# A change to a kernel

A Trainium2 kernel in raw Bass. Each change is traced through the code before it is run; then its result is given, and at the end why.

## The inputs

From the reference program:

~~~python
D_MODEL = 1024
BATCH = 1
SEQ = 256
DEPTH = 4
CHUNK = 64
Q_BLOCK = 128
N_MIXERS = 3
RMS_EPS = 1e-6
NEG_INF = -1e30
SB_HEADS = 16
SB_HEAD_DIM = 64
MLA_HEADS = 16
MLA_NOPE = 64
MLA_ROPE = 32
MLA_V = 64
MLA_Q_RANK = 384
MLA_KV_RANK = 256
ROPE_THETA = 10000.0
SWA_Q_HEADS = 16
SWA_KV_HEADS = 4
SWA_HEAD_DIM = 64
SWA_WINDOW = 128
SWA_WINDOW_CHUNKS = SWA_WINDOW // CHUNK
SWA_KEYS = SWA_WINDOW_CHUNKS * CHUNK
REL_BUCKETS = 32
REL_MAX_DIST = 128
FFN_HIDDEN = -(-8 * D_MODEL // (3 * 256)) * 256
N_SB = (DEPTH + 2) // 3
N_MLA = (DEPTH + 1) // 3
N_SWA = DEPTH // 3
kernel_name = 'interleaved_stickbreak_mla_swa_sink_trunk'
_drawn_inputs = setup_inputs
def setup_inputs(seed: int = 0) -> dict:
    key = jax.random.key(seed)
    ks = iter(jax.random.split(key, 32))
    def w(shape, fan_in):
        return jax.random.normal(next(ks), shape, jnp.float32) * fan_in ** -0.5
    def gain(shape):
        return 1.0 + 0.02 * jax.random.normal(next(ks), shape, jnp.float32)
    def small(shape, s=0.02):
        return s * jax.random.normal(next(ks), shape, jnp.float32)
    D = D_MODEL
    swa_qkv_w = (SWA_Q_HEADS + 2 * SWA_KV_HEADS) * SWA_HEAD_DIM
    return {
        'x': jax.random.normal(next(ks), (BATCH, SEQ, D), jnp.float32),
        'attn_norm': gain((DEPTH, D)),
        'ffn_norm': gain((DEPTH, D)),
        'final_norm': gain((D,)),
        'rel_bias': small((REL_BUCKETS, SWA_Q_HEADS), 0.5),
        'sb_w_qkv': w((N_SB, D, 3 * SB_HEADS * SB_HEAD_DIM), D),
        'sb_w_o': w((N_SB, SB_HEADS * SB_HEAD_DIM, D), SB_HEADS * SB_HEAD_DIM),
        'mla_w_down': w((N_MLA, D, MLA_Q_RANK + MLA_KV_RANK + MLA_ROPE), D),
        'mla_q_norm': gain((N_MLA, MLA_Q_RANK)),
        'mla_kv_norm': gain((N_MLA, MLA_KV_RANK)),
        'mla_w_uq': w((N_MLA, MLA_Q_RANK, MLA_HEADS * (MLA_NOPE + MLA_ROPE)), MLA_Q_RANK),
        'mla_w_ukv': w((N_MLA, MLA_KV_RANK, MLA_HEADS * (MLA_NOPE + MLA_V)), MLA_KV_RANK),
        'mla_w_o': w((N_MLA, MLA_HEADS * MLA_V, D), MLA_HEADS * MLA_V),
        'swa_w_qkv': w((N_SWA, D, swa_qkv_w), D),
        'swa_b_qkv': small((N_SWA, swa_qkv_w)),
        'swa_sinks': small((N_SWA, SWA_Q_HEADS), 0.5),
        'swa_w_o': w((N_SWA, SWA_Q_HEADS * SWA_HEAD_DIM, D), SWA_Q_HEADS * SWA_HEAD_DIM),
        'swa_b_o': small((N_SWA, D)),
        'ffn_w_gate': w((DEPTH, D, FFN_HIDDEN), D),
        'ffn_w_up': w((DEPTH, D, FFN_HIDDEN), D),
        'ffn_w_down': w((DEPTH, FFN_HIDDEN, D), FFN_HIDDEN),
    }
def setup_inputs(seed=0):
    import zlib
    import numpy as np
    out = dict(_drawn_inputs(seed))
    spreads = {}
    factors = {'final_norm': 9.047,
     'mla_q_norm': 8.0,
     'mla_kv_norm': 8.0,
     'swa_b_qkv': 21.956,
     'swa_sinks': 64.0,
     'swa_b_o': 22.312,
     'rel_bias': 6.766}
    for name, (base, spread) in spreads.items():
        noise = np.random.default_rng([zlib.crc32(name.encode()), seed]).standard_normal(out[name].shape)
        drawn = base * np.exp(spread * noise) if base else spread * noise
        out[name] = __import__('jax').numpy.asarray(drawn.astype(out[name].dtype))
    for name, factor in factors.items():
        out[name] = (out[name] * factor).astype(out[name].dtype)
    return out
~~~

## The kernel

This version passes the check below. Parts that the changes do not touch are left out, as marked.

~~~python
import math
from collections import namedtuple
from contextlib import ExitStack
import numpy as np
import concourse.bass as bass
from concourse import mybir
FP32 = mybir.dt.float32
FP32R = mybir.dt.float32r
BF16 = mybir.dt.bfloat16
ALU = mybir.AluOpType
ACT = mybir.ActivationFunctionType
AX_X = mybir.AxisListType.X
P = 128
D = 1024
SEQ = 256
DEPTH = 4
CHUNK = 64
HEADS = 16
HD = 64
KT = D // P
PAIRS = KT // 2
PAIRS_OF_HEADS = HEADS // 2
FFN = -(-8 * D // (3 * 256)) * 256
FFN_CHUNKS = FFN // 256
FFN_T = FFN // P
Q_RANK, KV_RANK, ROPE = 384, 256, 32
QR_T, KVR_T = Q_RANK // P, KV_RANK // P
EPS = 1e-6
NEG = -1e30
SB_SCALE = HD ** -0.5
MLA_SCALE = (HD + ROPE) ** -0.5
SWA_SCALE = HD ** -0.5
REL = 191
REL_BUCKETS = 32
SB_V_BANKS = ((4, 5), (2, 3))
KV_TILE, ROT_TILE, Q_TILE = 0, 2, 3
MLA_DOWN_BANKS = (4, 5, 3)
MLA_V_BANKS = (0, 2, 3, 1)
MLA_Q_BANKS = (0, 2, 3, 1, 0, 1, 6, 0)
SWA_BANKS = (4, 5, 3, 3, 2)
SWA_UNIT = (0, 1, 3, 4, 5)
GATE_BANKS, UP_BANKS, DOWN_BANKS, OUT_LAST_BANK = (0, 2), (4, 6), (2, 3), 3
GROUPS = 8
UNIT = 16 * P
RAW_SLOTS = 3
SPLIT_SLOTS = 3
SB_UNITS, MLA_UNITS, SWA_UNITS, FFN_UNITS = 16, 12, 10, 3 * FFN_CHUNKS
DOWN_UNIT = 2 * FFN_CHUNKS
MIXER_UNITS = [SB_UNITS, MLA_UNITS, SWA_UNITS, SB_UNITS]
MIXER_BASE = [sum(MIXER_UNITS[:i]) + i * FFN_UNITS for i in range(DEPTH)]
FFN_BASE = [MIXER_BASE[i] + MIXER_UNITS[i] for i in range(DEPTH)]
UNITS = FFN_BASE[-1] + FFN_UNITS
NORMS = 2 * DEPTH + 1
WARM_UP = 6
PIECES = [(u, c * UNIT // n, (c + 1) * UNIT // n) for u, n in enumerate((4, 4, 2)) for c in range(n)]
SHARED = 8 * HEADS * SEQ + 8 * D + 20 * SEQ
TOKEN_SUMS = [3 if n == 4 else 2 if n in (0, 6) else 0 for n in range(NORMS)]
DOWN_EVENTS = sorted([(FFN_T * (t + 1), 0, t) for t in range(KT)] + [(16 * (j + 1), 1, j) for j in range(FFN_CHUNKS)])
C_IDENT, C_NEGTRI, C_NEGONE, C_ONE, C_KSUM = (i * P for i in range(5))
C_QROPE = 5 * P
C_KROPE = C_QROPE + 256
C_ONEHOT = C_KROPE + 256
C_TABLE = C_ONEHOT + 192
C_SBMASK = C_TABLE
C_MLAMASK = C_SBMASK + 384
C_ALLNEG = C_MLAMASK + 384
C_WIDTH = C_ALLNEG + CHUNK
MASKS = C_WIDTH - C_TABLE
G_NORM = 0
G_CQ = G_NORM + 8 * NORMS
G_BQK = G_CQ + 6
G_BO = G_BQK + 10
G_SINK = G_BO + 8
G_WIDTH = G_SINK + GROUPS
def trunk(nc, w, x_in, consts, gains, bv, rel_rows, rel_scratch, out):
    ctx = ExitStack()
    with ctx:
        def sb(name, shape, dt=FP32):
            return ctx.enter_context(nc.sbuf_tensor(name, shape, dt))
        def sem(name):
            return ctx.enter_context(nc.semaphore(name))
        raw = [sb(f"raw{i}", [P, UNIT]) for i in range(RAW_SLOTS)]
        w_hi = [sb(f"w_hi{i}", [P, UNIT], FP32R) for i in range(SPLIT_SLOTS)]
        w_lo = [sb(f"w_lo{i}", [P, UNIT], FP32R) for i in range(SPLIT_SLOTS)]
        x = sb("x", [P, KT, SEQ])
        x_split = sb("x_split", [P, KT, 2, SEQ], FP32R)
        x_hi, x_lo = x_split[:, :, 0, :], x_split[:, :, 1, :]
        shared = -(-nc.sbuf_base // 32) * 32
        sb("shared", [P, SHARED // 4])
        def placed(name, shape, dt, at):
            return nc.alloc_sbuf_tensor_at(name, shape, dt, offset=shared + at)
        q_all = placed("q_all", [P, HEADS, SEQ], FP32, 0)
# ... lines 93 to 96 left out
        hid_split = placed("hid_split", [P, FFN_T, 2, SEQ], FP32R, 0)
# ... lines 98 to 105 left out
        scratch = sb("scratch", [P, 6 * 512])
# ... lines 107 to 116 left out
        ss = sb("ss", [P, 2, SEQ])
        RW = 514
# ... lines 119 to 124 left out
        small = sb("small", [P, 4, 16])
        two_banks = [ctx.enter_context(nc.psum_tensor(f"banks{i}", [P, 1024], FP32)) for i in range(4)]
        bank = [two_banks[i // 2][:, 512 * (i % 2):512 * (i % 2) + 512] for i in range(8)]
        ident = table[:, C_IDENT:C_IDENT + P]
        ones = table[:, C_ONE:C_ONE + P]
# ... lines 130 to 133 left out
        def pair(b):
            return bank[b][:, :].rearrange("p (a s) -> p a s", a=2)
# ... lines 136 to 147 left out
        def ffn_buf(c, i):
            return tok(buf(3 * (c % 2) + i, 512))
        def buf(i, n):
            return scratch[:, i * n:(i + 1) * n]
        def both(t):
            return t.unsqueeze(1).to_broadcast([P, 2, SEQ])
        def out_pair(j):
            return x[:, 2 * j:2 * j + 2, :]
        late_squares = (ss[:, 1, :], rope_k[:, :])
        last_squares = scratch[:, 5 * 512:5 * 512 + SEQ]
        def own(h):
            return slice(HD * h, HD * h + HD)
        def others(h):
            return own(1 - h)
        def head_blocks(v):
            return v.rearrange("p (h b q) -> p h b q", h=2, b=2)
# ... lines 164 to 168 left out
        def window_weights(g):
            return q_all[:, 8 + 2 * (g % 4):10 + 2 * (g % 4), :].rearrange("p a s -> p (a s)")
        def gain(n, k):
            return vec[:, G_NORM + 8 * n + k:G_NORM + 8 * n + k + 1]
        raw_loaded = [sem(f"raw_loaded{i}") for i in range(RAW_SLOTS)]
        hi_done = sem("hi_done")
        lo_done = sem("lo_done")
        unit_used = sem("unit_used")
        act_step = sem("act_step")
# ... lines 178 to 190 left out
        neg_tri_done = sem("neg_tri_done")
        cast_done = sem("cast_done")
        lut_summed = sem("lut_summed")
        lut_copied = sem("lut_copied")
        lut_stored = sem("lut_stored")
        rel_loaded = sem("rel_loaded")
        squared = sem("squared")
        two_squared = sem("two_squared")
        scaled = sem("scaled")
        out_ready = sem("out_ready")
        out_stored = sem("out_stored")
        def signals(tag, names):
            return namedtuple(f"Signals_{tag}", names)(*(sem(f"{n}_{tag}") for n in names.split()))
        norm = signals("norm", "six x_new hi lo ss sums ms guess rstd")
        latent = signals("lat", "c_new hi lo ss sums ms guess rstd")
# ... lines 206 to 214 left out
        def w_tile(slot, t, n=P):
            return w_hi[slot][:, t * n:(t + 1) * n], w_lo[slot][:, t * n:(t + 1) * n]
        block = ctx.enter_context(nc.Block())
        @block.sync
        def _(sp):
            def piece(i):
                u, first, last = PIECES[i]
                sp.dma_start(raw[u][:, first:last], w[u, :, first:last]).then_inc(piece_loaded[i], 16)
            sp.dma_start(x[:, 0:4, :], x_in[:, 0:4, :]).then_inc(x_loaded[0], 16)
            for i in range(4):
                piece(i)
            sp.dma_start(x[:, 4:8, :], x_in[:, 4:8, :]).then_inc(x_loaded[1], 16)
            for i in range(4, 8):
                piece(i)
            sp.dma_start(table[:, 0:C_KSUM], consts[:, 0:C_KSUM]).then_inc(one_loaded, 16)
            for i in range(8, 10):
                piece(i)
            with sp.Fori(0, UNITS // RAW_SLOTS - 1) as turn:
                for s in range(RAW_SLOTS):
                    sp.wait_ge(lo_done, turn * RAW_SLOTS + (s + 1))
                    sp.dma_start(raw[s][:, :], w[turn * RAW_SLOTS + (RAW_SLOTS + s), :, :]).then_inc(raw_loaded[s], 16)
            for j in range(PAIRS):
                sp.wait_ge(out_ready, j + 1)
                sp.dma_start(out[:, 2 * j:2 * j + 2, :], out_pair(j)).then_inc(out_stored, 16)
            sp.wait_ge(out_stored, 16 * PAIRS)
        @block.gpsimd
        def _(pool):
            steps = [0]
            def step(ins):
                steps[0] += 1
                ins.then_inc(pool_step, 1)
                pool.wait_ge(pool_step, steps[0])
            def masks():
                pool.wait_ge(one_loaded, 16)
                pool.tensor_copy(ident_b[:, :], ident).then_inc(cast_done, 1)
                pool.wait_ge(masks_loaded, 16)
                pool.tensor_copy(mask_b[:, :], scratch[:, 0:MASKS]).then_inc(cast_done, 1)
            def model_squares(n):
                tiles = KT if n < NORMS - 1 else KT - 1
                for k in range(tiles):
                    if n % 2 and k >= 6:
                        pool.wait_ge(two_squared, n // 2 * 2 + k - 5)
                        dst = sq_sum if k == 6 else ss[:, 0, :]
                        ins = pool.tensor_tensor(dst[:, :], sq_sum[:, :], late_squares[k - 6], ALU.add)
                        if k == 6:
                            step(ins)
                        else:
                            ins.then_inc(norm.ss, 1)
                        continue
                    if n == 0:
                        pool.wait_ge(x_loaded[k // 4], 16)
                    elif n < NORMS - 1:
                        pool.wait_ge(norm.lo, 8 * n + (KT if n % 2 and k >= 4 else k + 1))
                    else:
                        pool.wait_ge(norm.x_new, 8 * (n - 1) + k + 1)
                    dst = sq_sum if k == 0 else sq
                    step(pool.tensor_tensor(dst[:, :], x[:, k, :], x[:, k, :], ALU.mult))
                    if k == tiles - 1:
                        pool.tensor_tensor(ss[:, 0, :], sq_sum[:, :], sq[:, :], ALU.add).then_inc(norm.ss, 1)
                    elif k:
                        step(pool.tensor_tensor(sq_sum[:, :], sq_sum[:, :], sq[:, :], ALU.add))
                    if n == NORMS - 1:
                        pool.tensor_scalar(x[:, k, :], x[:, k, :], gain(n, k), 1.0, ALU.mult,
                                           ALU.mult).then_inc(scaled, 1)
            def ffn_products(i):
                f, past = ffn, FFN_CHUNKS * i
                for c in range(FFN_CHUNKS):
                    gate, value = ffn_buf(c, 1), ffn_buf(c, 2)
                    pool.wait_ge(f.silu, past + c + 1)
                    pool.tensor_tensor(gate, gate, both(rstd[:, 0:SEQ]), ALU.mult).then_inc(f.scaled, 1)
                    pool.wait_ge(f.scaled, past + c + 1)
                    pool.wait_ge(f.u_new, past + c + 1)
                    pool.tensor_tensor(value, gate, value, ALU.mult).then_inc(f.hid, 1)
            def latent_squares():
# ... lines 289 to 350 left out
                    latent_squares()
                    mla_products()
                elif i == 2:
                    swa_products()
                model_squares(2 * i + 1)
                ffn_products(i)
            model_squares(NORMS - 1)
        @block.scalar
        def _(act):
            steps = [0]
            def step(ins):
                steps[0] += 1
                ins.then_inc(act_step, 1)
                return steps[0]
            def split(u):
                if u >= UNITS:
                    return
                slot = u % RAW_SLOTS
                act.wait_ge(raw_loaded[slot], 16 * (u // RAW_SLOTS))
                act.wait_ge(unit_used, u - SPLIT_SLOTS + 1)
                act.activation(w_hi[slot][:, :], raw[slot][:, :], ACT.Copy).then_inc(hi_done, 1)
            def split_piece(i):
# ... lines 373 to 376 left out
            def norm_hi(n, k):
                if n:
                    act.wait_ge(norm.x_new, 8 * (n - 1) + k + 1)
                act.activation(x_hi[:, k, :], x[:, k, :], ACT.Identity, scale=gain(n, k)).then_inc(norm.hi, 1)
            def first_guess(s, count, first, last):
                act.wait_ge(s.ms, count)
                t = step(act.activation(guess[:, first:last], ms[:, first:last], ACT.Ln))
                act.wait_ge(act_step, t)
                act.activation(guess[:, first:last], guess[:, first:last], ACT.Exp, scale=-0.5).then_inc(s.guess, 1)
            def out_projection(i):
                b = FFN_BASE[i] - 4
                for j in range(PAIRS):
                    if j < PAIRS - 1:
                        split(b + j + SPLIT_SLOTS)
                    norm_hi(2 * i + 1, 2 * j)
                    norm_hi(2 * i + 1, 2 * j + 1)
                split(b + PAIRS - 1 + SPLIT_SLOTS)
                for a in range(2):
                    act.activation(late_squares[a], x[:, 6 + a, :], ACT.Square).then_inc(two_squared, 1)
# ... lines 396 to 431 left out
                def out_hi(p):
                    act.wait_ge(m.av, p + 1)
                    act.activation(o_hi[:, p, :], bank[6 + p % 2][:, 0:SEQ], ACT.Copy).then_inc(m.o_hi, 1)
# ... lines 435 to 495 left out
                def out_hi(p):
                    act.wait_ge(m.av, p + 1)
                    act.activation(o_hi[:, p, :], mla_out(p)[:, 0:SEQ], ACT.Copy).then_inc(m.o_hi, 1)
# ... lines 499 to 539 left out
                def out_hi(r):
                    act.wait_ge(m.av, 2 * r + 2)
                    act.activation(o_hi[:, 2 * r:2 * r + 2, :], pair(r), ACT.Copy).then_inc(m.o_hi, 1)
# ... lines 543 to 569 left out
                out_hi(2)
                split(b + 8)
                copy_pt(6)
                copy_pt(7)
                out_hi(3)
                out_projection(i)
            def swiglu(i):
                f, b, n, past = ffn, FFN_BASE[i], 2 * i + 1, FFN_CHUNKS * i
                def gate_half(c):
                    act.wait_ge(unit_used, b + 2 * c + 1)
                    if c >= 2:
                        act.wait_ge(f.silu, past + c - 1)
                    act.activation(ffn_buf(c, 0), halves(GATE_BANKS[c % 2], 1), ACT.Copy).then_inc(f.g_part, 1)
                def up_half(c):
                    act.wait_ge(unit_used, b + 2 * c + 2)
                    if c >= 2:
                        act.wait_ge(f.lo, past + c - 1)
                    act.activation(ffn_buf(c, 2), halves(UP_BANKS[c % 2], 1), ACT.Copy).then_inc(f.u_part, 1)
                def silu(c):
                    act.wait_ge(f.g_new, past + c + 1)
                    if c >= 2:
                        act.wait_ge(f.hid, past + c - 1)
                    act.activation(ffn_buf(c, 1), ffn_buf(c, 0), ACT.Silu).then_inc(f.silu, 1)
                def hid_hi_part(c):
                    act.wait_ge(f.hid, past + c + 1)
                    act.activation(hid_split[:, 2 * c:2 * c + 2, 0, :], ffn_buf(c, 2), ACT.Copy).then_inc(f.hi, 1)
                for c in range(FFN_CHUNKS):
                    gate_half(c)
                    if c == 0:
                        split(b + 3)
                        up_half(0)
                        split(b + 4)
                        first_guess(norm, n + 1, 0, SEQ + TOKEN_SUMS[n])
                        act.preload_act_table(ACT.Silu)
                        silu(0)
                        split(b + 5)
                    else:
                        hid_hi_part(c - 1)
                        silu(c)
                        if c > 1:
                            split(b + 2 * c + 3)
                        up_half(c)
                        split(b + 2 * c + 4)
                hid_hi_part(FFN_CHUNKS - 1)
                act.preload_act_table_set("natural_log_exp_and_others")
                for _, is_split, e in DOWN_EVENTS:
                    if is_split:
                        split(b + DOWN_UNIT + e + SPLIT_SLOTS)
                    elif i < DEPTH - 1:
                        norm_hi(n + 1, e)
                    elif e == KT - 1:
                        act.wait_ge(norm.x_new, 8 * n + KT)
                        act.activation(last_squares, x[:, e, :], ACT.Square).then_inc(squared, 1)
                        act.wait_ge(squared, 1)
                        act.activation(x[:, e, :], x[:, e, :], ACT.Identity, scale=gain(n + 1, e)).then_inc(scaled, 1)
            act.dma_start(vec[:, :], gains).then_inc(vec_loaded, 16)
            act.preload_act_table_set("natural_log_exp_and_others")
            act.wait_ge(vec_loaded, 16)
            for j in range(PAIRS):
                if j % 2 == 0:
                    act.wait_ge(x_loaded[j // 2], 16)
# ... lines 631 to 635 left out
            split_piece(9)
            act.dma_start(scratch[:, 0:MASKS], consts[:, C_TABLE:C_WIDTH]).then_inc(masks_loaded, 16)
            act.dma_start(table[:, C_KSUM:C_TABLE], consts[:, C_KSUM:C_TABLE]).then_inc(table_loaded, 16)
            act.dma_start(rel_in[:, :], rel_rows).then_inc(rel_in_loaded, 16)
            act.dma_start(bv_rows[:, :], bv).then_inc(bv_loaded, 16)
            for i in range(DEPTH):
                (stick_breaking, latent_attention, window_attention)[i % 3](i)
                swiglu(i)
            first_guess(norm, NORMS, 0, SEQ)
        @block.vector
        def _(dve):
            steps = [0]
            def step(ins):
                steps[0] += 1
                ins.then_inc(dve_step, 1)
                dve.wait_ge(dve_step, steps[0])
            def split(u):
                if u >= UNITS:
                    return
                slot = u % RAW_SLOTS
                dve.wait_ge(hi_done, u + 1)
                dve.tensor_tensor(w_lo[slot][:, :], raw[slot][:, :], w_hi[slot][:, :].bitcast(FP32),
                                  ALU.subtract).then_inc(lo_done, 1)
            def split_piece(i):
                u, first, last = PIECES[i]
# ... lines 661 to 667 left out
            def norm_lo(n, k):
                dve.wait_ge(norm.hi, 8 * n + k + 1)
                dve.scalar_tensor_tensor(x_lo[:, k, :], x[:, k, :], gain(n, k), x_hi[:, k, :].bitcast(FP32),
                                         ALU.mult, ALU.subtract).then_inc(norm.lo, 1)
# ... lines 672 to 683 left out
            def model_rstd(n):
                mean_square(n)
                refine(norm, n + 1, 0, SEQ + TOKEN_SUMS[n], rstd)
            R = rstd[:, 0:SEQ]
            def out_projection(i):
                u, n = FFN_BASE[i] - 4, 2 * i + 1
                def add(t):
                    if t == 6:
                        dve.wait_ge(norm.six, i + 1)
                    else:
                        dve.wait_ge(unit_used, u + t // 2 + 1)
                    src = bank[OUT_LAST_BANK][:, 0:SEQ] if t == 7 else pair(4 + t // 2 % 2)[:, t % 2, :]
                    if i == 2:
                        dve.scalar_tensor_tensor(x[:, t, :], src, vec[:, G_BO + t:G_BO + t + 1], x[:, t, :], ALU.add,
                                                 ALU.add).then_inc(norm.x_new, 1)
                    else:
                        dve.tensor_tensor(x[:, t, :], src, x[:, t, :], ALU.add).then_inc(norm.x_new, 1)
                for t in range(4):
                    add(t)
                split(u + SPLIT_SLOTS)
                norm_lo(n, 0)
                norm_lo(n, 1)
                split(u + SPLIT_SLOTS + 1)
                norm_lo(n, 2)
                norm_lo(n, 3)
                add(4)
                add(5)
                norm_lo(n, 4)
                norm_lo(n, 5)
                add(6)
                norm_lo(n, 6)
                add(7)
                norm_lo(n, 7)
                split(u + SPLIT_SLOTS + 2)
                split(u + SPLIT_SLOTS + 3)
# ... lines 719 to 842 left out
                def lo(p):
                    dve.wait_ge(m.o_hi, p + 1)
                    out_lo(m, o_lo[:, p, :], mla_out(p)[:, 0:SEQ], o_hi[:, p, :])
# ... lines 846 to 912 left out
                def lo(r):
                    dve.wait_ge(m.o_hi, r + 1)
                    out_lo(m, o_lo[:, 2 * r:2 * r + 2, :], pair(r), o_hi[:, 2 * r:2 * r + 2, :])
# ... lines 916 to 943 left out
                inverse(6)
                inverse(7)
                lo(2)
                split(b + 8)
                lo(3)
                out_projection(i)
            def swiglu(i):
                f, b, n, past = ffn, FFN_BASE[i], 2 * i + 1, FFN_CHUNKS * i
                def gate_sum(c):
                    dve.wait_ge(f.g_part, past + c + 1)
                    dve.tensor_tensor(ffn_buf(c, 0), halves(GATE_BANKS[c % 2], 0), ffn_buf(c, 0),
                                      ALU.add).then_inc(f.g_free, 1)
                def gate_scaled(c):
                    dve.wait_ge(f.g_free, past + c + 1)
                    dve.tensor_tensor(ffn_buf(c, 0), ffn_buf(c, 0), both(R), ALU.mult).then_inc(f.g_new, 1)
                def up_sum(c):
                    dve.wait_ge(f.u_part, past + c + 1)
                    dve.tensor_tensor(ffn_buf(c, 2), halves(UP_BANKS[c % 2], 0), ffn_buf(c, 2),
                                      ALU.add).then_inc(f.u_new, 1)
                def hid_lo_part(c):
                    dve.wait_ge(f.hi, past + c + 1)
                    dve.tensor_tensor(hid_split[:, 2 * c:2 * c + 2, 1, :], ffn_buf(c, 2),
                                      hid_split[:, 2 * c:2 * c + 2, 0, :].bitcast(FP32), ALU.subtract).then_inc(f.lo, 1)
                for c in range(FFN_CHUNKS):
                    gate_sum(c)
                    if c == 0:
                        split(b + 3)
                        up_sum(0)
                        mean_square(n)
                        split(b + 4)
                        refine(norm, n + 1, 0, SEQ + TOKEN_SUMS[n], rstd)
                        gate_scaled(0)
                        split(b + 5)
                    else:
                        gate_scaled(c)
                        hid_lo_part(c - 1)
                        if c > 1:
                            split(b + 2 * c + 3)
                        up_sum(c)
                        split(b + 2 * c + 4)
                hid_lo_part(FFN_CHUNKS - 1)
                def add(t):
                    if t < KT - 1:
                        dve.wait_ge(f.acc, (KT - 1) * i + t + 1)
                    else:
                        dve.wait_ge(unit_used, b + FFN_UNITS)
                    halves = pair(DOWN_BANKS[t % 2])
                    step(dve.tensor_tensor(x[:, t, :], halves[:, 1, :], x[:, t, :], ALU.add))
                    dve.tensor_tensor(x[:, t, :], halves[:, 0, :], x[:, t, :], ALU.add).then_inc(norm.x_new, 1)
                for _, is_split, e in DOWN_EVENTS:
                    if is_split:
                        split(b + DOWN_UNIT + e + SPLIT_SLOTS)
                    else:
                        add(e)
                        if i < DEPTH - 1:
                            norm_lo(n + 1, e)
            dve.memset(k_all[:, 0:2, :], 0.0).then_inc(zeros_set, 1)
            dve.wait_ge(vec_loaded, 16)
            for j in range(PAIRS):
                if j % 2 == 0:
                    dve.wait_ge(x_loaded[j // 2], 16)
                norm_lo(0, 2 * j)
                norm_lo(0, 2 * j + 1)
                split_piece(2 * j)
                split_piece(2 * j + 1)
            split_piece(8)
            split_piece(9)
            for i in range(DEPTH):
                (stick_breaking, latent_attention, window_attention)[i % 3](i)
                swiglu(i)
            n = 2 * DEPTH
            model_rstd(n)
            dve.wait_ge(scaled, KT)
            for j in range(PAIRS):
                dve.tensor_tensor(out_pair(j), out_pair(j), both(R), ALU.mult).then_inc(out_ready, 1)
        @block.tensor
        def _(pe):
            pe.wait_ge(zeros_set, 1)
            for _ in range(WARM_UP):
                pe.matmul(bank[7][:, 0:SEQ], k_all[:, 0, 0:P], k_all[:, 1, :], start=True, stop=True)
            def moving_weights(dst, wt, xt, first, last):
                (wh, wl), (xh, xl) = wt, xt
                for n, (a, v) in enumerate(((xh, wh), (xl, wh), (xh, wl))):
                    ins = pe.matmul(dst, a, v, start=first and n == 0, stop=last and n == 2, skip_group_check=True)
                return ins
# ... lines 1029 to 1039 left out
            def part(u, b, xt, tiles, new=None, count=None):
# ... lines 1041 to 1046 left out
                if tiles[-1] == KT - 1:
                    last.then_inc(unit_used, 1)
            def two_tiles(u, b, xt, new=None, before=0):
                pe.wait_ge(lo_done, u + 1)
                part(u, b, xt, range(KT), new, lambda k: before + k + 1)
            def model_sums(n):
                if n == 0:
                    pe.wait_ge(one_loaded, 16)
                pe.wait_ge(norm.ss, n + 1)
                last = pe.matmul(bank[6][:, 0:SEQ], ones, ss[:, 0, :], start=True, stop=n < NORMS - 1)
                if n == NORMS - 1:
                    pe.wait_ge(squared, 1)
                    last = pe.matmul(bank[6][:, 0:SEQ], ones, last_squares, start=False, stop=True)
                for t, first in enumerate((0, P, CHUNK)[:TOKEN_SUMS[n]]):
                    last = pe.matmul(bank[6][:, SEQ + t:SEQ + t + 1], ss[:, 0, first:first + P], ones[:, 0:1],
                                     start=True, stop=True)
                last.then_inc(norm.sums, 1)
            def o_tile(k):
                return o_split[:, k, :, :]
            def out_part(i, j, tiles):
                u, per_count = FFN_BASE[i] - 4 + j, 2 if i == 2 else 1
                if tiles[0] == 0:
                    pe.wait_ge(lo_done, u + 1)
                part(u, 4 + j, o_tile, tiles, mixer[i].o_lo, lambda k: k // per_count + 1)
            def out_rest(i):
# ... lines 1072 to 1418 left out
                out_part(i, 0, range(4, 6))
                values(3)
                out_part(i, 1, range(4, 6))
                out_part(i, 0, range(6, 8))
                out_part(i, 1, range(6, 8))
                out_rest(i)
            def swiglu(i):
                f, b, n, past = ffn, FFN_BASE[i], 2 * i + 1, FFN_CHUNKS * i
                def two_halves(u, first_bank, runs, new):
                    pe.wait_ge(lo_done, u + 1)
                    for run in runs:
                        for k in run:
                            if new:
                                pe.wait_ge(norm.lo, 8 * n + k + 1)
                            for a in range(2):
                                high_halves(first_bank + a, w_tile(u % 3, a * KT + k), x_tile(k), k == 0)
                        if u == b + 2:
                            model_sums(n)
                        for k in run:
                            for a in range(2):
                                last = low_half(first_bank + a, w_tile(u % 3, a * KT + k), x_tile(k), k == KT - 1)
                    last.then_inc(unit_used, 1)
                for c in range(FFN_CHUNKS):
                    if c >= 2:
                        pe.wait_ge(f.g_free, past + c - 1)
                    two_halves(b + 2 * c, GATE_BANKS[c % 2], (range(KT),) if c else (range(0, 6), range(6, KT)), c == 0)
                    if c >= 2:
                        pe.wait_ge(f.u_new, past + c - 1)
                    elif c == 1:
                        pe.wait_ge(norm.ms, n + 1)
                    two_halves(b + 2 * c + 1, UP_BANKS[c % 2], (range(KT),), False)
                pe.wait_ge(f.g_free, past + FFN_CHUNKS - 1)
                for t in range(KT):
                    if t >= 2:
                        pe.wait_ge(norm.x_new, 8 * n + t - 1)
                    first = t * FFN_T
                    ends = sorted({first, first + FFN_T, *range(-(-first // 16) * 16, first + FFN_T, 16)})
                    for begin, end in zip(ends, ends[1:]):
                        u, tiles = b + DOWN_UNIT + begin // 16, range(begin, end)
                        if begin % 16 == 0:
                            pe.wait_ge(lo_done, u + 1)
                        for at in tiles:
                            k = at - first
                            if t == 0 and k % 2 == 0:
                                pe.wait_ge(f.lo, past + k // 2 + 1)
                            high_halves(DOWN_BANKS[t % 2], w_tile(u % 3, at % 16), hid_split[:, k, :, :], k == 0)
                        for at in tiles:
                            k = at - first
                            last = low_half(DOWN_BANKS[t % 2], w_tile(u % 3, at % 16), hid_split[:, k, :, :],
                                            k == FFN_T - 1)
                        if end % 16 == 0:
                            last.then_inc(unit_used, 1)
                        else:
                            last.then_inc(f.acc, 1)
            for i in range(DEPTH):
                (stick_breaking, latent_attention, window_attention)[i % 3](i)
                swiglu(i)
            model_sums(2 * DEPTH)
def bucket_of(rel):
    half = REL_BUCKETS // 2
    exact = half // 2
    n = np.abs(rel)
    large = exact + (np.log(np.maximum(n, 1).astype(np.float32) / np.float32(exact))
                     / np.float32(math.log(128 / exact)) * np.float32(half - exact)).astype(np.int32)
    return np.where(rel > 0, half, 0) + np.where(n < exact, n, np.minimum(large, half - 1))
# ... lines 1484 to 1509 left out
def tiled(w):
    k, m = w.shape
    return w.reshape(k // P, P, m // P, P).transpose(1, 2, 0, 3)
def units(a):
    return a.reshape(P, -1, UNIT).transpose(1, 0, 2)
def moving(w, cols):
    k, m = w.shape
    return w.reshape(k // P, P, m // cols, cols).transpose(1, 2, 0, 3)
def window_heads():
    return [(2 * kp + half) * 4 + g for kp in range(2) for g in range(4) for half in range(2)]
def stream(a):
# ... lines 1521 to 1523 left out
    for i in range(DEPTH):
# ... lines 1525 to 1547 left out
            w[[b + 1, b + 3, b + 4, b + 5]] = units(tiled(qkv[:, perm]))
            w[b + 2] = units(moving(qkv[:, D + 256:], 256))[0]
            w[b + 6:b + 10] = units(tiled(a["swa_w_o"][j][perm]))
        b = FFN_BASE[i]
        for c, n in enumerate(("ffn_w_gate", "ffn_w_up")):
            w[b + c:b + DOWN_UNIT:2] = units(tiled(a[n][i]))
        w[b + DOWN_UNIT:b + FFN_UNITS] = units(tiled(a["ffn_w_down"][i]))
    return w
def by_tile(v):
    return v.reshape(-1, P).T
def kernel(**inputs):
    import concourse.bacc as bacc
    from concourse.bass_utils import run_bass_kernel_spmd
    a = {n: np.asarray(v) for n, v in inputs.items()}
    perm = np.concatenate([np.arange(h * HD, (h + 1) * HD) for h in window_heads()])
    group = [[(2 * (g // 4) + g % 2) * 4 + 2 * (g // 2 % 2) + t for t in range(2)] for g in range(GROUPS)]
    vec = np.zeros((P, G_WIDTH), np.float32)
    for n in range(NORMS):
        v = a["final_norm"] if n == NORMS - 1 else a[("attn_norm", "ffn_norm")[n % 2]][n // 2]
        vec[:, G_NORM + 8 * n:G_NORM + 8 * n + 8] = by_tile(v)
    vec[:, G_CQ + KV_TILE:G_CQ + KV_TILE + 2] = by_tile(a["mla_kv_norm"][0])
    vec[:, G_CQ + Q_TILE:G_CQ + Q_TILE + 3] = by_tile(a["mla_q_norm"][0])
    bias = a["swa_b_qkv"][0]
    vec[:, G_BQK:G_BQK + 8] = by_tile(bias[perm])
    vec[:, G_BQK + 8:G_BQK + 10] = by_tile(bias[D:D + 256])
# ... lines 1573 to 1575 left out
    arrays = {
        "w": stream(a),
        "x_in": np.ascontiguousarray(a["x"][0].T.reshape(KT, P, SEQ).transpose(1, 0, 2)),
        "consts": constants(),
        "gains": vec,
        "bv": np.ascontiguousarray(np.broadcast_to(bias[D + 256:], (P, 256))),
        "rel_rows": np.ascontiguousarray(a["rel_bias"][:, sum(group, [])]),
    }
    nc = bacc.Bacc("TRN2", target_bir_lowering=False, num_devices=1)
    dram = {n: nc.dram_tensor(n, v.shape, FP32, kind="ExternalInput").ap() for n, v in arrays.items()}
    scratch = nc.dram_tensor("rel_scratch", (16, CHUNK, 192), FP32, kind="Internal").ap()
    out = nc.dram_tensor("out", (P, KT, SEQ), FP32, kind="ExternalOutput").ap()
    trunk(nc, dram["w"], dram["x_in"], dram["consts"], dram["gains"], dram["bv"], dram["rel_rows"], scratch, out)
    r = run_bass_kernel_spmd(nc, [arrays], core_ids=[0])
    y = np.asarray(r.results[0]["out"])
    return np.ascontiguousarray(y.transpose(2, 1, 0).reshape(1, SEQ, D))
~~~

## The check

Each version is built for the chip and then run in the instruction-level simulator with its race detector on. The run must end, and the outputs must be finite and agree with the reference within bounds. A version can fail by a data race, a semaphore race, a deadlock, NaN or inf, wrong values, a read of memory that it has not written, or a refusal by the build. The simulator fills memory that was never written with NaN and refuses most reads of bytes that still belong to an earlier tile.

## Change 1, to the kernel above

~~~diff
--- before.py
+++ after.py
@@ -50,7 +50,7 @@
 MIXER_BASE = [sum(MIXER_UNITS[:i]) + i * FFN_UNITS for i in range(DEPTH)]
 FFN_BASE = [MIXER_BASE[i] + MIXER_UNITS[i] for i in range(DEPTH)]
 UNITS = FFN_BASE[-1] + FFN_UNITS
-NORMS = 2 * DEPTH + 1
+NORMS = 2 * DEPTH
 WARM_UP = 6
 PIECES = [(u, c * UNIT // n, (c + 1) * UNIT // n) for u, n in enumerate((4, 4, 2)) for c in range(n)]
 SHARED = 8 * HEADS * SEQ + 8 * D + 20 * SEQ
@@ -72,7 +72,7 @@
 G_BO = G_BQK + 10
 G_SINK = G_BO + 8
 G_WIDTH = G_SINK + GROUPS
-def trunk(nc, w, x_in, consts, gains, bv, rel_rows, rel_scratch, out):
+def trunk(nc, w, x_in, consts, gains, bv, final_rows, rel_rows, rel_scratch, out):
     ctx = ExitStack()
     with ctx:
         def sb(name, shape, dt=FP32):
@@ -83,7 +83,12 @@
         w_hi = [sb(f"w_hi{i}", [P, UNIT], FP32R) for i in range(SPLIT_SLOTS)]
         w_lo = [sb(f"w_lo{i}", [P, UNIT], FP32R) for i in range(SPLIT_SLOTS)]
         x = sb("x", [P, KT, SEQ])
-        x_split = sb("x_split", [P, KT, 2, SEQ], FP32R)
+        split_at = -(-nc.sbuf_base // 32) * 32
+        sb("x_split_space", [P, KT, 2, SEQ])
+        x_split = nc.alloc_sbuf_tensor_at("x_split", [P, KT, 2, SEQ], FP32R, offset=split_at)
+        y_rows = nc.alloc_sbuf_tensor_at("y_rows", [P, 2, D], FP32, offset=split_at)
+        y_gain = nc.alloc_sbuf_tensor_at("y_gain", [P, D], FP32, offset=split_at + 8 * D)
+        y_part = nc.alloc_sbuf_tensor_at("y_part", [P, 2, 512], FP32, offset=split_at + 12 * D)
         x_hi, x_lo = x_split[:, :, 0, :], x_split[:, :, 1, :]
         shared = -(-nc.sbuf_base // 32) * 32
         sb("shared", [P, SHARED // 4])
@@ -151,10 +156,9 @@
             return scratch[:, i * n:(i + 1) * n]
         def both(t):
             return t.unsqueeze(1).to_broadcast([P, 2, SEQ])
-        def out_pair(j):
-            return x[:, 2 * j:2 * j + 2, :]
+        def y_bank(t, half):
+            return bank[2 * t + half]
         late_squares = (ss[:, 1, :], rope_k[:, :])
-        last_squares = scratch[:, 5 * 512:5 * 512 + SEQ]
         def own(h):
             return slice(HD * h, HD * h + HD)
         def others(h):
@@ -194,9 +198,15 @@
         lut_copied = sem("lut_copied")
         lut_stored = sem("lut_stored")
         rel_loaded = sem("rel_loaded")
-        squared = sem("squared")
+        y_done = sem("y_done")
+        y_squared = sem("y_squared")
+        y_ms = sem("y_ms")
+        y_guess = sem("y_guess")
+        y_rstd = sem("y_rstd")
+        y_gained = sem("y_gained")
+        gain_loaded = sem("gain_loaded")
         two_squared = sem("two_squared")
-        scaled = sem("scaled")
+        y_scaled = sem("y_scaled")
         out_ready = sem("out_ready")
         out_stored = sem("out_stored")
         def signals(tag, names):
@@ -233,10 +243,10 @@
                 for s in range(RAW_SLOTS):
                     sp.wait_ge(lo_done, turn * RAW_SLOTS + (s + 1))
                     sp.dma_start(raw[s][:, :], w[turn * RAW_SLOTS + (RAW_SLOTS + s), :, :]).then_inc(raw_loaded[s], 16)
-            for j in range(PAIRS):
-                sp.wait_ge(out_ready, j + 1)
-                sp.dma_start(out[:, 2 * j:2 * j + 2, :], out_pair(j)).then_inc(out_stored, 16)
-            sp.wait_ge(out_stored, 16 * PAIRS)
+            for t in range(2):
+                sp.wait_ge(out_ready, t + 1)
+                sp.dma_start(out[:, t, 0:512], y_rows[:, t, 0:512]).then_inc(out_stored, 16)
+            sp.wait_ge(out_stored, 16 * 4)
         @block.gpsimd
         def _(pool):
             steps = [0]
@@ -250,8 +260,7 @@
                 pool.wait_ge(masks_loaded, 16)
                 pool.tensor_copy(mask_b[:, :], scratch[:, 0:MASKS]).then_inc(cast_done, 1)
             def model_squares(n):
-                tiles = KT if n < NORMS - 1 else KT - 1
-                for k in range(tiles):
+                for k in range(KT):
                     if n % 2 and k >= 6:
                         pool.wait_ge(two_squared, n // 2 * 2 + k - 5)
                         dst = sq_sum if k == 6 else ss[:, 0, :]
@@ -263,19 +272,14 @@
                         continue
                     if n == 0:
                         pool.wait_ge(x_loaded[k // 4], 16)
-                    elif n < NORMS - 1:
+                    else:
                         pool.wait_ge(norm.lo, 8 * n + (KT if n % 2 and k >= 4 else k + 1))
-                    else:
-                        pool.wait_ge(norm.x_new, 8 * (n - 1) + k + 1)
                     dst = sq_sum if k == 0 else sq
                     step(pool.tensor_tensor(dst[:, :], x[:, k, :], x[:, k, :], ALU.mult))
-                    if k == tiles - 1:
+                    if k == KT - 1:
                         pool.tensor_tensor(ss[:, 0, :], sq_sum[:, :], sq[:, :], ALU.add).then_inc(norm.ss, 1)
                     elif k:
                         step(pool.tensor_tensor(sq_sum[:, :], sq_sum[:, :], sq[:, :], ALU.add))
-                    if n == NORMS - 1:
-                        pool.tensor_scalar(x[:, k, :], x[:, k, :], gain(n, k), 1.0, ALU.mult,
-                                           ALU.mult).then_inc(scaled, 1)
             def ffn_products(i):
                 f, past = ffn, FFN_CHUNKS * i
                 for c in range(FFN_CHUNKS):
@@ -354,7 +358,6 @@
                     swa_products()
                 model_squares(2 * i + 1)
                 ffn_products(i)
-            model_squares(NORMS - 1)
         @block.scalar
         def _(act):
             steps = [0]
@@ -573,6 +576,23 @@
                 copy_pt(7)
                 out_hi(3)
                 out_projection(i)
+            def final_rows_out():
+                sums, guesses = small[:, 0, 0:4], small[:, 1, 0:4]
+                for t in range(2):
+                    for half in range(2):
+                        act.wait_ge(y_done, 2 * t + half + 1)
+                        act.activation(buf(half, 512), y_bank(t, half)[:, :], ACT.Square,
+                                       accum_out=sums[:, 2 * t + half:2 * t + half + 1]).then_inc(y_squared, 1)
+                    act.wait_ge(y_ms, t + 1)
+                    at = step(act.activation(guesses[:, t:t + 1], small[:, 0, 6 + t:7 + t], ACT.Ln))
+                    act.wait_ge(act_step, at)
+                    act.activation(guesses[:, t:t + 1], guesses[:, t:t + 1], ACT.Exp, scale=-0.5).then_inc(y_guess, 1)
+                    act.wait_ge(y_gained, t + 1)
+                    act.wait_ge(y_rstd, t + 1)
+                    act.activation(y_rows[:, t, 512:D], y_part[:, t, :], ACT.Identity,
+                                   scale=small[:, 2, t:t + 1]).then_inc(y_scaled, 1)
+                    act.wait_ge(y_scaled, t + 1)
+                    act.dma_start(out[:, t, 512:D], y_rows[:, t, 512:D]).then_inc(out_stored, 16)
             def swiglu(i):
                 f, b, n, past = ffn, FFN_BASE[i], 2 * i + 1, FFN_CHUNKS * i
                 def gate_half(c):
@@ -610,18 +630,20 @@
                             split(b + 2 * c + 3)
                         up_half(c)
                         split(b + 2 * c + 4)
+                if i == DEPTH - 1:
+                    act.dma_start(y_gain[:, :], final_rows).then_inc(gain_loaded, 16)
                 hid_hi_part(FFN_CHUNKS - 1)
                 act.preload_act_table_set("natural_log_exp_and_others")
+                if i == DEPTH - 1:
+                    for u in range(b + DOWN_UNIT + SPLIT_SLOTS, UNITS):
+                        split(u)
+                    final_rows_out()
+                    return
                 for _, is_split, e in DOWN_EVENTS:
                     if is_split:
                         split(b + DOWN_UNIT + e + SPLIT_SLOTS)
-                    elif i < DEPTH - 1:
+                    else:
                         norm_hi(n + 1, e)
-                    elif e == KT - 1:
-                        act.wait_ge(norm.x_new, 8 * n + KT)
-                        act.activation(last_squares, x[:, e, :], ACT.Square).then_inc(squared, 1)
-                        act.wait_ge(squared, 1)
-                        act.activation(x[:, e, :], x[:, e, :], ACT.Identity, scale=gain(n + 1, e)).then_inc(scaled, 1)
             act.dma_start(vec[:, :], gains).then_inc(vec_loaded, 16)
             act.preload_act_table_set("natural_log_exp_and_others")
             act.wait_ge(vec_loaded, 16)
@@ -641,7 +663,6 @@
             for i in range(DEPTH):
                 (stick_breaking, latent_attention, window_attention)[i % 3](i)
                 swiglu(i)
-            first_guess(norm, NORMS, 0, SEQ)
         @block.vector
         def _(dve):
             steps = [0]
@@ -947,6 +968,23 @@
                 split(b + 8)
                 lo(3)
                 out_projection(i)
+            def final_rows_out():
+                dve.wait_ge(gain_loaded, 16)
+                for t in range(2):
+                    dve.wait_ge(y_done, 2 * t + 2)
+                    dve.tensor_tensor(y_part[:, t, :], y_bank(t, 1)[:, :], y_gain[:, 512:D], ALU.mult).then_inc(y_gained, 1)
+                    total, mean = small[:, 0, 4 + t:5 + t], small[:, 0, 6 + t:7 + t]
+                    g, r = small[:, 1, t:t + 1], small[:, 2, t:t + 1]
+                    dve.wait_ge(y_squared, 2 * t + 2)
+                    step(dve.tensor_tensor(total, small[:, 0, 2 * t:2 * t + 1], small[:, 0, 2 * t + 1:2 * t + 2], ALU.add))
+                    dve.tensor_scalar(mean, total, 1.0 / D, EPS, ALU.mult, ALU.add).then_inc(y_ms, 1)
+                    dve.wait_ge(y_guess, t + 1)
+                    step(dve.tensor_tensor(r, g, g, ALU.mult))
+                    step(dve.scalar_tensor_tensor(r, r, -0.5, mean, ALU.mult, ALU.mult))
+                    dve.scalar_tensor_tensor(r, r, 1.5, g, ALU.add, ALU.mult).then_inc(y_rstd, 1)
+                    dve.wait_ge(y_rstd, t + 1)
+                    dve.scalar_tensor_tensor(y_rows[:, t, 0:512], y_bank(t, 0)[:, :], r, y_gain[:, 0:512], ALU.mult,
+                                             ALU.mult).then_inc(out_ready, 1)
             def swiglu(i):
                 f, b, n, past = ffn, FFN_BASE[i], 2 * i + 1, FFN_CHUNKS * i
                 def gate_sum(c):
@@ -990,13 +1028,17 @@
                     halves = pair(DOWN_BANKS[t % 2])
                     step(dve.tensor_tensor(x[:, t, :], halves[:, 1, :], x[:, t, :], ALU.add))
                     dve.tensor_tensor(x[:, t, :], halves[:, 0, :], x[:, t, :], ALU.add).then_inc(norm.x_new, 1)
+                if i == DEPTH - 1:
+                    for u in range(b + DOWN_UNIT + SPLIT_SLOTS, UNITS):
+                        split(u)
+                    final_rows_out()
+                    return
                 for _, is_split, e in DOWN_EVENTS:
                     if is_split:
                         split(b + DOWN_UNIT + e + SPLIT_SLOTS)
                     else:
                         add(e)
-                        if i < DEPTH - 1:
-                            norm_lo(n + 1, e)
+                        norm_lo(n + 1, e)
             dve.memset(k_all[:, 0:2, :], 0.0).then_inc(zeros_set, 1)
             dve.wait_ge(vec_loaded, 16)
             for j in range(PAIRS):
@@ -1011,11 +1053,6 @@
             for i in range(DEPTH):
                 (stick_breaking, latent_attention, window_attention)[i % 3](i)
                 swiglu(i)
-            n = 2 * DEPTH
-            model_rstd(n)
-            dve.wait_ge(scaled, KT)
-            for j in range(PAIRS):
-                dve.tensor_tensor(out_pair(j), out_pair(j), both(R), ALU.mult).then_inc(out_ready, 1)
         @block.tensor
         def _(pe):
             pe.wait_ge(zeros_set, 1)
@@ -1053,10 +1090,7 @@
                 if n == 0:
                     pe.wait_ge(one_loaded, 16)
                 pe.wait_ge(norm.ss, n + 1)
-                last = pe.matmul(bank[6][:, 0:SEQ], ones, ss[:, 0, :], start=True, stop=n < NORMS - 1)
-                if n == NORMS - 1:
-                    pe.wait_ge(squared, 1)
-                    last = pe.matmul(bank[6][:, 0:SEQ], ones, last_squares, start=False, stop=True)
+                last = pe.matmul(bank[6][:, 0:SEQ], ones, ss[:, 0, :], start=True, stop=True)
                 for t, first in enumerate((0, P, CHUNK)[:TOKEN_SUMS[n]]):
                     last = pe.matmul(bank[6][:, SEQ + t:SEQ + t + 1], ss[:, 0, first:first + P], ones[:, 0:1],
                                      start=True, stop=True)
@@ -1422,6 +1456,31 @@
                 out_part(i, 0, range(6, 8))
                 out_part(i, 1, range(6, 8))
                 out_rest(i)
+            def final_rows_out(f, b, past):
+                for t in (1, 0):
+                    pe.wait_ge(f.g_free, past + FFN_CHUNKS - t)
+                    for k in range(KT):
+                        pe.matmul(y_bank(t, k // 4)[:, k % 4 * P:k % 4 * P + P], x[:, k, t * P:(t + 1) * P], ident,
+                                  is_transpose=True, start=k % 4 == 0, stop=False, skip_group_check=True)
+                def add_product(u, k, t, half):
+                    xt = tuple(hid_split[:, 2 * u + k, a, t * P:(t + 1) * P] for a in range(2))
+                    return moving_weights(y_bank(t, half)[:, :], w_tile((b + DOWN_UNIT + u) % 3, 2 * k + half, 512), xt, False,
+                                          u == FFN_CHUNKS - 1 and k == 1)
+                for u in range(FFN_CHUNKS):
+                    pe.wait_ge(lo_done, b + DOWN_UNIT + u + 1)
+                    pe.wait_ge(f.lo, past + u + 1)
+                    if u < FFN_CHUNKS - 1:
+                        for k in range(2):
+                            for t in range(2):
+                                for half in range(2):
+                                    last = add_product(u, k, t, half)
+                        last.then_inc(unit_used, 1)
+                    else:
+                        for t in range(2):
+                            for half in range(2):
+                                for k in range(2):
+                                    last = add_product(u, k, t, half)
+                                last.then_inc(y_done, 1)
             def swiglu(i):
                 f, b, n, past = ffn, FFN_BASE[i], 2 * i + 1, FFN_CHUNKS * i
                 def two_halves(u, first_bank, runs, new):
@@ -1447,6 +1506,9 @@
                     elif c == 1:
                         pe.wait_ge(norm.ms, n + 1)
                     two_halves(b + 2 * c + 1, UP_BANKS[c % 2], (range(KT),), False)
+                if i == DEPTH - 1:
+                    final_rows_out(f, b, past)
+                    return
                 pe.wait_ge(f.g_free, past + FFN_CHUNKS - 1)
                 for t in range(KT):
                     if t >= 2:
@@ -1473,7 +1535,6 @@
             for i in range(DEPTH):
                 (stick_breaking, latent_attention, window_attention)[i % 3](i)
                 swiglu(i)
-            model_sums(2 * DEPTH)
 def bucket_of(rel):
     half = REL_BUCKETS // 2
     exact = half // 2
@@ -1551,7 +1612,8 @@
         b = FFN_BASE[i]
         for c, n in enumerate(("ffn_w_gate", "ffn_w_up")):
             w[b + c:b + DOWN_UNIT:2] = units(tiled(a[n][i]))
-        w[b + DOWN_UNIT:b + FFN_UNITS] = units(tiled(a["ffn_w_down"][i]))
+        down = a["ffn_w_down"][i]
+        w[b + DOWN_UNIT:b + FFN_UNITS] = units(tiled(down) if i < DEPTH - 1 else moving(down, D))
     return w
 def by_tile(v):
     return v.reshape(-1, P).T
@@ -1563,7 +1625,7 @@
     group = [[(2 * (g // 4) + g % 2) * 4 + 2 * (g // 2 % 2) + t for t in range(2)] for g in range(GROUPS)]
     vec = np.zeros((P, G_WIDTH), np.float32)
     for n in range(NORMS):
-        v = a["final_norm"] if n == NORMS - 1 else a[("attn_norm", "ffn_norm")[n % 2]][n // 2]
+        v = a[("attn_norm", "ffn_norm")[n % 2]][n // 2]
         vec[:, G_NORM + 8 * n:G_NORM + 8 * n + 8] = by_tile(v)
     vec[:, G_CQ + KV_TILE:G_CQ + KV_TILE + 2] = by_tile(a["mla_kv_norm"][0])
     vec[:, G_CQ + Q_TILE:G_CQ + Q_TILE + 3] = by_tile(a["mla_q_norm"][0])
@@ -1579,13 +1641,14 @@
         "consts": constants(),
         "gains": vec,
         "bv": np.ascontiguousarray(np.broadcast_to(bias[D + 256:], (P, 256))),
+        "final_rows": np.ascontiguousarray(np.broadcast_to(a["final_norm"], (P, D))),
         "rel_rows": np.ascontiguousarray(a["rel_bias"][:, sum(group, [])]),
     }
     nc = bacc.Bacc("TRN2", target_bir_lowering=False, num_devices=1)
     dram = {n: nc.dram_tensor(n, v.shape, FP32, kind="ExternalInput").ap() for n, v in arrays.items()}
     scratch = nc.dram_tensor("rel_scratch", (16, CHUNK, 192), FP32, kind="Internal").ap()
-    out = nc.dram_tensor("out", (P, KT, SEQ), FP32, kind="ExternalOutput").ap()
-    trunk(nc, dram["w"], dram["x_in"], dram["consts"], dram["gains"], dram["bv"], dram["rel_rows"], scratch, out)
+    out = nc.dram_tensor("out", (P, 2, D), FP32, kind="ExternalOutput").ap()
+    trunk(nc, dram["w"], dram["x_in"], dram["consts"], dram["gains"], dram["bv"], dram["final_rows"], dram["rel_rows"], scratch, out)
     r = run_bass_kernel_spmd(nc, [arrays], core_ids=[0])
     y = np.asarray(r.results[0]["out"])
-    return np.ascontiguousarray(y.transpose(2, 1, 0).reshape(1, SEQ, D))
+    return np.ascontiguousarray(y.transpose(1, 0, 2).reshape(1, SEQ, D))
~~~

### Trace

1. Hunks in order.
 - `NORMS` goes from 9 to 8, which moves `G_CQ` and the later columns.
 - `trunk` gains `final_rows`.
 - `x_split` becomes a placed tensor over `x_split_space`, sharing bytes with `y_rows`, `y_gain` and `y_part`.
 - `out_pair` and `last_squares` go. `y_bank(t, half)` names banks 0 to 3.
 - `squared` and `scaled` go. The `y_*` semaphores and `gain_loaded` come.
 - SP stores `y_rows[:, t, 0:512]` twice.
 - GpSimd loses the ninth norm.
 - ScalarE gains `final_rows_out` and the gain DMA, and the last layer returns early.
 - VectorE does likewise.
 - TensorE loses the last sums and gains transposes plus `add_product`.
 - The host re-tiles the last `ffn_w_down`, and `out` becomes `(P, 2, D)`.

2. Placement. `x_split` holds 8·2·256·4 = 16384 bytes per partition. `y_rows` takes 0–8191, `y_gain` 8192–12287 and `y_part` 12288–16383. All three fit. Growth is alignment only, plus the same 16384 bytes as before.

3. Is `y_gain` loaded while `x_split` is still read? FFN is 2816, so `FFN_CHUNKS` is 11 and `DOWN_UNIT` is 22. Before the DMA, ScalarE ran `up_half(10)`, with `act.wait_ge(unit_used, b + 2 * c + 2)` = b+22. That value is the end of unit b+21, the last up product. The `x_lo` writes and `x_hi` reads on VectorE precede TensorE's `norm.lo` waits, so they are covered too. The writes of `y_part` and `y_rows` sit behind `y_done`, which comes later on TensorE. Closed.

4. Norm indices. `vec` and the kernel share `NORMS`, and n runs 0 to 7, so `gain(n, k)` stays below column 64. `model_squares` for n = 1..7 takes the old `norm.lo` wait; odd n finishes through `late_squares`. `TOKEN_SUMS` has eight entries, and n = 4 and 6 keep theirs. The removed ninth norm takes its waits on `norm.x_new`, `squared` and `scaled` with it; no printed line still uses `squared` or `scaled`.

5. Weight units. The chunk loop splits through b+2·10+4 = b+24. The new loop covers b+25 to b+32, and `UNITS` is b+33. The first needs `unit_used` = b+23, posted by `add_product` unit 0. A middle one, b+28, needs b+26, from unit 3. The last needs b+30, from unit 7. Unit 10 posts no `unit_used`, and the highest printed wait is b+30. The 186 units over 3 slots leave SP's loop intact.

6. Can the tail deadlock? Unit 0 on TensorE needs `lo_done` b+23, which is the split of b+22 in chunk 9, and `f.lo` past+1. Units 1 and 2 use splits from chunk 10. `hid_hi_part(10)` and `hid_lo_part(10)` come before the new split loops and depend on GpSimd's `f.hid` and on VectorE, not on the down product. Unit 10 then meets `f.lo` past+11. In the final part, ScalarE waits `y_ms`, VectorE posts it after both `y_squared`; VectorE waits `y_guess`, ScalarE posts it; `y_gained` was posted earlier and `y_rstd` follows. No cycle in either turn.

7. PSUM before the transposes. Chunk 9 gates use banks 2, 3 and chunk 10 uses 0, 1. For t = 1 the wait is `f.g_free` past+10, the end of `gate_sum(9)`; for t = 0 it is past+11. `gate_sum` itself waits for `f.g_part`, so ScalarE's read is done as well. Closed for all four banks.

8. Accumulation. `start=k % 4 == 0` clears each bank once, at k = 0 and k = 4. The other three transposes find clear bits and overwrite disjoint 128-column ranges. The Trainium skill (PSUM page) reports that an fp32 transpose sets the bits, the exception being bf16/fp8 output. `moving_weights(..., False, ...)` never starts again, so the down product adds onto the residual. Output is fp32, as is `x`.

9. Is `x` final at the transposes? TensorE passed `norm.lo` for all eight tiles of norm 7, each after its `norm.x_new`. Nothing writes `x` afterwards in the last layer. `ident` was loaded at the start, under `one_loaded`.

10. Shapes and values. `moving(down, D)` gives (128, 1, 22, 1024); each unit holds two k-tiles. `w_tile(slot, 2k+half, 512)` starts at 1024k + 512·half, up to column 2048. Stationary is [128, 128] of `hid_split` tile 2u+k; moving is [128, 512], one bank. Token t·128+p lands on partition p, matching `y.transpose(1, 0, 2)`.

11. Norm arithmetic. Two `accum_out` sums are added, then scaled by 1/1024 with `EPS`. The refinement forms g(1.5 − 0.5·mean·g²). Each dependent VectorE step is waited through `step`, `y_guess` or `y_rstd`. The ScalarE half computes (y·gain)·r and the VectorE half y·r·gain, so they agree.

12. Scratch. The squares land in `buf(0)` and `buf(1)`, chunk 10's gate and silu buffers. GpSimd's last access to `buf(1)` precedes `f.hid` past+11, which `hid_hi_part(10)` awaited. Chunk 10's `buf(2)`, read by VectorE, is not touched. `small` was last used in left-out lines of earlier mixers; its printed accesses are ordered.

13. Same-bank accesses. ScalarE squares bank 2t+1 after `y_done` 2t+2, and VectorE multiplies `y_bank(t, 1)` after the same value, with nothing between. Both are reads and no byte changes. The skill's PSUM page says that even two reads of one bank × quadrant collide on silicon and can return wrong data. Whether the check counts a read beside a read as a conflict is not settled by the printed lines. VectorE's later read of bank 2t follows `y_squared`, and TensorE is by then in other banks. This place stays open.

14. Stores. SP waits `out_ready`; ScalarE waits its own `y_scaled`. Four DMAs add 64 to `out_stored`, and SP waits for all 64, so no subset meets it. DRAM ranges are disjoint.

15. Weighing. Values, banks, weight slots, overlays and waits close. The one remaining exposure is the unordered pair of reads on banks 1 and 3; as no write is involved, no byte-level race follows. The riskiest new access that closes is the overlay write of `y_gain`, held by `act.wait_ge(unit_used, b + 2 * c + 2)`. The forecast is a pass, with a bank conflict on those reads as the likeliest alternative.

Verdict before the run: it passes the check (chance of passing: 69 in 100).

### Result

The version failed with a data race.

~~~text
PsumBankConflict: PSUM bank conflict (core 0): Activation READ(banks0) and the earlier DVE READ(banks0) both use PSUM bank 1, partitions 0-31, and nothing orders them: the earlier instruction is DVE instruction #842 and engine Activation is only synchronized with DVE instructions through #841.
Prior Instruction I-4085 : DVE TensorTensor wait:S[y_done]>=2 out=[dt.float32@y_part_52_set:[[1024, 128], [1, 512]]] in=[dt.float32@banks0_set+512:[[1024, 128], [1, 512]], dt.float32@y_gain_51_set+512:[[1024, 128], [1, 512]]] op=AluOpType.mult  update:S[y_gained]++1
Current Instruction I-2388 : ACT Activation wait:S[y_done]>=2 out=[dt.float32@scratch_set+512:[[3072, 128], [1, 512]], dt.float32@small_set+1:[[64, 128], [1, 1]]] in=[dt.float32@banks0_set+512:[[1024, 128], [1, 512]], 0, 1, 0] func=ActivationFunctionType.Square  update:S[y_squared]++1
~~~

## Trying a fix

Step 13 left this place open. DVE #842 (I-4085) and Activation I-2388 both read bank 1 after `y_done>=2`; Activation knows DVE only through #841. VectorE's existing `y_squared` wait follows that product, so it has to precede it, for both values of `t`.

~~~diff
--- before.py
+++ after.py
@@ -973,8 +973,8 @@
                 for t in range(2):
                     dve.wait_ge(y_done, 2 * t + 2)
+                    dve.wait_ge(y_squared, 2 * t + 2)
                     dve.tensor_tensor(y_part[:, t, :], y_bank(t, 1)[:, :], y_gain[:, 512:D], ALU.mult).then_inc(y_gained, 1)
                     total, mean = small[:, 0, 4 + t:5 + t], small[:, 0, 6 + t:7 + t]
                     g, r = small[:, 1, t:t + 1], small[:, 2, t:t + 1]
-                    dve.wait_ge(y_squared, 2 * t + 2)
                     step(dve.tensor_tensor(total, small[:, 0, 2 * t:2 * t + 1], small[:, 0, 2 * t + 1:2 * t + 2], ALU.add))
                     dve.tensor_scalar(mean, total, 1.0 / D, EPS, ALU.mult, ALU.add).then_inc(y_ms, 1)
~~~

`y_squared` 2t+2 is posted when ScalarE finishes squaring bank 2t+1, so both of VectorE's bank reads in a turn now follow both squares. No cycle arises: ScalarE posts those squares before it waits for `y_ms`, and `y_gained` still precedes `y_ms` on VectorE. No count or space changes. The remaining risk is a second fault behind the first, such as an order on `small` that rests on left-out lines, or a value error in the new tail. Chance of passing: 87 in 100.

The patched version passed the check.

The pass confirms that one wait between the two readers was enough, and no further fault appeared; the patched version was not run on a chip. It cures the fault at both turns and keeps the whole change. It gives up a possible overlap of the gain product with ScalarE's first square, which reads another bank; the overlap with the second square was the fault. With VectorE's `y_squared` wait left where change 1 had it, a wait for `y_gained` at `t + 1` before ScalarE's second square would order the same pair the other way. Added to the patched version, that wait would deadlock.

## Why change 1 failed

The Trainium skill's PSUM page gives the rule: two engines may not use one bank × quadrant at once, reads against reads included. Before the change, VectorE's `add` was the printed reader of the down-product banks, while ScalarE's `DOWN_EVENTS` loop read none of those banks.

A chip would be harmed wherever the two reads overlap: the page measured status 1004, with mostly wrong data. This kernel on a chip was not run.

The trace in hindsight. Step 13 reached the exact pair and the page's rule, then left the place open because the printed lines did not settle "Whether the check counts a read beside a read as a conflict". Step 15 wrote "Values, banks, weight slots, overlays and waits close", which does not hold for banks 1 and 3, and forecast a pass because "as no write is involved, no byte-level race follows", keeping a bank conflict only as the likeliest alternative.

The assumption was that a race needs a write. For PSUM the conflict goes by bank and quadrant, and the check counts it as a data race. Here two engines read one bank behind equal thresholds on one producer's semaphore, with no wait between them; that was enough to forecast a failure.

Of the deciding steps, 5, 6, 7 and 14 hold when recounted. Step 12's word on `small` rests partly on left-out lines; the patched version passed with those accesses unchanged.

To carry over. When a change makes two of TensorE, ScalarE and VectorE access one PSUM bank and quadrant, check that something orders the two accesses to each other; a wait by both for the same value of a third engine's semaphore does not. Reads and writes count alike, and so do two reads.
